# A change to a kernel

A Trainium2 kernel in raw Bass. Each change is traced through the code before it is run; then its result is given, and at the end why.

## The inputs

From the reference program:

~~~python
D_MODEL = 2048
BATCH = 1
SEQ = 256
DEPTH = 1
PLE_DIM = 256
A_HEADS = 16
A_KV_GROUPS = 4
A_REP = A_HEADS // A_KV_GROUPS
HEAD_DIM = 64
A_WIDTH = A_HEADS * HEAD_DIM
A_KV_WIDTH = A_KV_GROUPS * HEAD_DIM
CMP_LEN = 32
CMP_STRIDE = 16
CMP_RATIO = CMP_LEN // CMP_STRIDE
SEL_BLOCK = 64
SEL_TOP_N = 16
WINDOW = 512
Q_BLOCK = 128
FORCE_BONUS = 1000.0
B_WIDTH = D_MODEL // 2
B_GROUPS = 8
B_GROUP_DIM = B_WIDTH // B_GROUPS
B_CHUNK = 128
N_BRANCHES = 2
NEG = -1e30
EPS = 1e-6
IN_SPLITS = [A_WIDTH,
             6 * A_KV_WIDTH,
             3 * A_HEADS,
             A_WIDTH,
             2 * B_WIDTH,
             B_WIDTH,
             N_BRANCHES * D_MODEL]
IN_WIDTH = int(sum(IN_SPLITS))
SPLIT_IDX = [int(c) for c in np.cumsum(IN_SPLITS)[:-1]]
DEPTH_2 = 2
N_META = 16
GRID_W = 64
EPS_2 = 1e-5
N_EVEN = (DEPTH_2 + 1) // 2
N_ODD = DEPTH_2 // 2
SSD_HEAD_DIM = 64
SSD_WIDTH = D_MODEL
SSD_HEADS = SSD_WIDTH // SSD_HEAD_DIM
SSD_GROUPS = 8
SSD_STATE = 128
def setup_inputs(seed=0):
    out = dict(first_inputs(seed))
    for name, value in second_inputs(seed + 1).items():
        if name != "x":
            out[name + "_2"] = value
    return out
def setup_inputs(seed=0):
    import zlib
    import numpy as np
    out = dict(_drawn_inputs(seed))
    spreads = {}
    factors = {'cmp_pe_k': 8.0,
     'cmp_w1_k': 3.673,
     'cmp_w2_k': 3.627,
     'cmp_pe_v': 5.703,
     'ln_v_g': 7.526,
     'ln_v_b': 8.0,
     'sgu_b': 4.974,
     'e_norm_g_2': 3.155,
     'e_conv_b_2': 3.18,
     'e_ssd_norm_g_2': 4.87,
     'e_dw_b_2': 7.323,
     'e_ln_g_2': 8.0,
     'e_ln_b_2': 8.0,
     'o_norm_g_2': 8.0,
     'o_rpb_2': 8.0,
     'final_norm_g_2': 22.166,
     'e_D_2': 37.911}
    for name, (base, spread) in spreads.items():
        noise = np.random.default_rng([zlib.crc32(name.encode()), seed]).standard_normal(out[name].shape)
        drawn = base * np.exp(spread * noise) if base else spread * noise
        out[name] = __import__('jax').numpy.asarray(drawn.astype(out[name].dtype))
    for name, factor in factors.items():
        out[name] = (out[name] * factor).astype(out[name].dtype)
    return out
~~~

## The kernel

This version passes the check below. Parts that the changes do not touch are left out, as marked.

~~~python
from contextlib import ExitStack
import concourse.bass as bass
from concourse import mybir
F = mybir.dt.float32
R = mybir.dt.float32r
ALU = mybir.AluOpType
ACT = mybir.ActivationFunctionType
AX = mybir.AxisListType
ds = bass.ds
P = 128
D = 2048
DT = D // P
S1 = 256
META = 16
T2 = S1 + META
HD = 64
NEG = -1e30
UNITS = 32
HEADS, GROUPS = 16, 4
CMP_LEN, CMP_STRIDE = 32, 16
NC = S1 // CMP_STRIDE - 1
# ... lines 22 to 26 left out
SH, SG, SN = 32, 8, 128
K5, K31 = 5, 31
EPS2 = 1e-5
GRID = 64
# ... lines 31 to 48 left out
SEED = 3
# ... lines 50 to 57 left out
        self.name, self.its, self.chunks, self.pairs, self.c0, self.p0 = name, its, chunks, pairs, c0, p0
        self.end = c0 + chunks
        self.ppi = pairs // its if its else pairs
ST = {}
_c = _p = 0
for _n, _i, _k, _q in _STREAMS:
    ST[_n] = Stream(_n, _i, _k, _q, _c, _p)
# ... lines 65 to 69 left out
KIND = [n if n in NARROW or n == "ple" else "" for n in STREAM_OF]
_SPLITS = [("h1", 4), ("p", 1), ("oa1", 4), ("ob1", 4), ("merged", 4), ("x1", 4), ("h2", 4), ("h2s", 4), ("ya", 4),
           ("yb", 4), ("h3", 4), ("o3", 4)]
SPL = {}
_g = 0
# ... lines 75 to 81 stand in the diff
    for _h in range(2):
# ... lines 83 to 90 stand in the diff
        self.eng, self.sem, self.n = eng, sem, 0
    def do(self, ins):
        ins.then_inc(self.sem, 1)
        self.n += 1
    def sync(self, back=0):
        self.eng.wait_ge(self.sem, self.n - back)
def build(nc, A, out):
    with ExitStack() as ctx:
# ... lines 99 to 101 left out
        def S(name):
            if name not in sems:
                sems[name] = ctx.enter_context(nc.semaphore(name))
            return sems[name]
# ... lines 106 to 112 left out
        ident = sb("ident", [P, P])
        ones = sb("ones", [P, P])
        triF = sb("tri_f", [P, P])
        triB = sb("tri_b", [P, P])
# ... lines 117 to 122 left out
        Dcol = sb("d_cols", [P, DT])
        AN = 20352
        arena = sb("arena", [P, AN])
        ps = ctx.enter_context(nc.psum_tensor("ps", [P, 8, 512], F))
        def ar(off, *dims):
            n = 1
            for d in dims:
                n *= d
            assert off + n <= AN, (off, dims)
            v = arena[:, off:off + n]
            if len(dims) == 1:
                return v
            names = "abcd"[:len(dims)]
            kw = {names[i]: dims[i] for i in range(len(dims))}
            return v.rearrange(f"p ({' '.join(names)}) -> p {' '.join(names)}", **kw)
# ... lines 138 to 192 left out
        GU = ar(0, DT, T2)
        XBC = ar(4352, 32, T2)
        XS = ar(4352, DT, T2)
        ZB2 = ar(8704, DT, T2)
        q = 13056
# ... lines 198 to 222 stand in the diff
        KT = ar(0, DT, T2)
        VO = ar(4352, 3, D)
        QO = ar(10496, DT, S1)
        q = 14592
        BIAS = ar(q, 6, 2, T2)
# ... lines 228 to 237 left out
        bias_dram = nc.dram_tensor("bias_by_column", [SH, GRID, 7, GRID], F, kind="Internal").ap()
        cum_dram = nc.dram_tensor("cum_rows", [2 * SH, T2], F, kind="Internal").ap()
# ... lines 240 to 248 left out
        SRC = {"kvc": (W_in, AW, 0), "qa": (W_in, 0, 0), "qb": (W_in, AW // 2, 0),
# ... lines 250 to 280 left out
        def load_chunk(sp_eng, s, i, dst, src):
# ... lines 282 to 284 left out
            sp_eng.dma_start(dst, src).then_inc(landed[c % RING], 16)
        def load_stream(sp_eng, name, between=None):
            s = ST[name]
            w, col, row = SRC[name]
            per = s.chunks // s.pairs
            for i in range(s.chunks):
                r = row + 8 * (i % per)
                at = col + 256 * (i // per)
                load_chunk(sp_eng, s, i, wide[(s.c0 + i) % RING], w[:, r:r + 8, at:at + 256])
                if between is not None:
                    between(i)
        def split_hi(act, c, n):
            if c >= CHUNKS:
                return
            if n == 0:
                act.wait_ge(landed[c % RING], 16 * (c // RING + 1))
            if c >= 2:
                same = KIND[c] == KIND[c - 2]
                act.wait_ge(half_done, 2 * c + n - 3 if same else 2 * c - 2)
            nc.scalar.activation(half_view(whi[c % 2], c, n), half_view(raw[c % RING], c, n), ACT.Copy).then_inc(hi_ready, 1)
        def split_lo(eng, kind, c, n):
            if c >= CHUNKS or LO[2 * c + n][0] != kind:
                return
            own = nc.vector if kind == "dve" else nc.gpsimd
            eng.wait_ge(hi_ready, 2 * c + n + 1)
            own.tensor_tensor(half_view(wlo[c % 2], c, n), half_view(raw[c % RING], c, n), half_view(whi[c % 2], c, n).bitcast(F),
                              ALU.subtract).then_inc(lo_sem[kind], 1)
        def halves(eng, kind, c):
            for n in range(2):
                if kind == "act":
                    split_hi(eng, c, n)
                else:
                    split_lo(eng, kind, c, n)
# ... lines 318 to 332 left out
        def multiply(pe, s, i, n, NT, off=0, tile0=0, need=None):
            cpp = s.chunks // s.pairs
            c = s.c0 + i
            j = i // cpp
            b = 2 * ((s.p0 + j) % 2)
            if n == 0 and i % cpp == 0 and s.p0 + j >= 2:
                pe.wait_ge(acc_free, s.p0 + j - 1)
            lo_wait(pe, c, n)
            for k in range(8):
                t = tile0 + 8 * (i % cpp) + k
                if need is not None and n == 0 and j == 0:
                    g0, groups = SPL[need]
                    per = 8 * cpp // groups
                    if (t - tile0) % per == 0:
                        pe.wait_ge(ml_ready, g0 + (t - tile0) // per + 1)
                wh = hi8[c % 2][:, k, n * P:(n + 1) * P]
                wl = lo8[c % 2][:, k, n * P:(n + 1) * P]
                xh, xl = MH[:, t, off:off + NT], ML[:, t, off:off + NT]
                o = ps[:, b + n, 0:NT]
                nc.tensor.matmul(o, wh, xh, start=(i % cpp == 0 and k == 0), stop=False)
                nc.tensor.matmul(o, wh, xl, start=False, stop=False)
                mm = nc.tensor.matmul(o, wl, xh, start=False, stop=(i % cpp == cpp - 1 and k == 7))
            mm.then_inc(half_done, 1)
        def stream_pe(pe, name, NT=S1, off=0, tile0=0, need=None, lo=0, hi=None):
            s = ST[name]
            for i in range(lo, s.chunks if hi is None else hi):
                for n in range(2):
                    multiply(pe, s, i, n, NT, off, tile0, need)
# ... lines 361 to 377 left out
        def split_op_act(act, name, src, hi, per, free_at=0, only=None):
# ... lines 379 to 381 left out
            for g in range(n) if only is None else [only]:
                act.wait_ge(src_ready, g0 + g + 1)
                nc.scalar.activation(hi(g), src(g), ACT.Copy).then_inc(mh_ready, 1)
        def split_op_dve(dve, name, src, hi, lo, g):
            g0, n = SPL[name]
            dve.wait_ge(mh_ready, g0 + g + 1)
            nc.vector.tensor_tensor(lo(g), src(g), hi(g).bitcast(F), ALU.subtract).then_inc(ml_ready, 1)
# ... lines 389 to 391 left out
        def op(t, NT, n=4, tile0=0, off=0):
# ... lines 393 to 405 left out
        def lo_scaled(dve, name, src, row, g):
            g0, _ = SPL[name]
            dve.wait_ge(mh_ready, g0 + g + 1)
            for t in range(4 * g, 4 * g + 4):
                x = src(t)
                NT = x.shape[-1]
# ... lines 412 to 414 left out
        def square_pair(act, e, j, src):
            if j >= 3:
                act.wait_ge(sq_used, 7 * e + j - 2)
            nc.scalar.activation(SQZ[:, 0 if j == 0 else 1 + j % 2, :, 0:src.shape[-1]], src, ACT.Square).then_inc(sq_done, 1)
        def sum_pair(dve, e, j, NT):
# ... lines 420 to 422 left out
            nc.vector.tensor_tensor(SQZ[:, 0, :, 0:NT], SQZ[:, 0, :, 0:NT], SQZ[:, 1 + j % 2, :, 0:NT], ALU.add).then_inc(sq_used, 1)
# ... lines 424 to 430 left out
        def _(sp_eng):
            for tt in range(2):
                nc.sync.dma_start(xnat[:, tt], A["x"][0, P * tt:P * tt + P, :]).then_inc(S(f"x_landed_{tt}"), 16)
                if tt == 0:
                    nc.sync.dma_start(NGB, bass.AP(A["norm_g"].tensor, 0, [[0, P], [S1, 8], [1, S1]])).then_inc(S("norm_g_landed"), 16)
# ... lines 436 to 446 left out
            for n in ("upa", "upb", "out1", "pgate", "gv"):
                load_stream(sp_eng, n)
            s = ST["dt"]
            load_chunk(sp_eng, s, 0, raw[s.c0 % RING][:, 0:DT * 64].rearrange("p (t n) -> p t n", t=DT),
                       W_ein[:, :, E_DT:E_ZB])
            for n in ("gg", "xs", "bc"):
                load_stream(sp_eng, n)
            sp_eng.wait_ge(S("cum_rows_ready"), 2)
            for d in range(2):
# ... lines 456 to 469 stand in the diff
                sp_eng.wait_ge(S("bias_used"), max(0, 2 * (H // 2) - 4) + SEED)
                for r in range(2):
                    row = KH - 1 - r
                    src = bass.AP(bias_dram.tensor, H * (GRID * 7 * GRID) + row * GRID,
                                  [[7 * GRID, GRID], [-2 * GRID, 2], [1, KH * GRID]])
                    nc.sync.dma_start(BIAS[GRID * r:GRID * (r + 1), e, :, META:T2], src).then_inc(S(f"bias_landed_{e}"), 16)
            def bias_after(i):
                if i < 4:
                    load_bias(i)
                elif 4 <= i - 3 < SH:
                    load_bias(i - 3)
            s = ST["kq"]
            for i in range(s.chunks):
                r, at = 8 * (i % 2), 256 * (i // 4) + (D if i % 4 < 2 else 0)
# ... lines 484 to 486 left out
            def gain_row(i):
                if i == 0:
                    sp_eng.wait_ge(S("n_pv"), SH + SEED)
                    nc.sync.dma_start(FNG, bass.AP(A["final_norm_g_2"].tensor, 0, [[0, P], [1, D]])).then_inc(S("final_g_landed"), 16)
            load_stream(sp_eng, "o3", between=gain_row)
            for half in range(2):
                for tt in range(2):
                    cols = slice(1024 * half, 1024 * half + 1024)
                    sp_eng.wait_ge(S(("out_by_act", "out_by_dve")[tt]), half + 1)
                    nc.sync.dma_start(out[0, P * tt:P * tt + P, cols], onat[:, tt, cols]).then_inc(S("out_stored"), 16)
            sp_eng.wait_ge(S("out_stored"), 4 * 16)
        @block.gpsimd
        def _(pool):
            g = Steps(pool, S("pool_step"))
            def side(name):
                stream_side(pool, "pool", name)
# ... lines 503 to 521 left out
            for src, r, n in srcs:
                nc.gpsimd.dma_start(PR[r:r + n, :], src).then_inc(S("params_landed"), 16)
# ... lines 524 to 532 left out
            def load_w1(j):
# ... lines 534 to 537 left out
                for half in range(2):
# ... lines 539 to 541 left out
                    nc.gpsimd.dma_start(W2[j][o, HD * half:HD * (half + 1)], A[f"cmp_w2_{nm}"][0]).then_inc(S(f"w1_landed_{nm}"), 16)
# ... lines 543 to 587 left out
            for half in range(2):
                src = bass.AP(A["e_D_2"].tensor, half, [[0, HD], [2, DT]])
# ... lines 590 to 633 left out
        def _(act):
            a = Steps(act, S("act_step"))
            def side(name, evac=None, **kw):
                stream_side(act, "act", name, evac, **kw)
# ... lines 638 to 662 left out
            def hidden_copy(j):
                def extra(i):
# ... lines 665 to 826 left out
            nc.scalar.dma_start(dtb, bass.AP(A["e_dt_bias_2"].tensor, 0, [[0, P], [1, 2 * SH]])).then_inc(S("dt_params"), 16)
            nc.scalar.dma_start(alog, bass.AP(A["e_A_log_2"].tensor, 0, [[0, P], [1, 2 * SH]])).then_inc(S("dt_params"), 16)
# ... lines 829 to 835 left out
            def gg_sigmoid(i):
                if i == 1:
                    softplus_exp()
                if i % 2 == 1:
                    act.wait_ge(acc_free, ST["gg"].p0 + i // 2 + 1)
                    t_ = TMP[:, (ST["gg"].p0 + i // 2) % 2]
                    nc.scalar.activation(t_, t_, ACT.Sigmoid).then_inc(S("gg_sig"), 1)
            def softplus_exp():
                act.wait_ge(S("dtr_ready"), 1)
                act.wait_ge(S("dt_params"), 32)
                nc.scalar.activation(sp[1], sp[0], ACT.Abs).then_inc(S("sp_abs"), 1)
                act.wait_ge(S("sp_abs"), 1)
                nc.scalar.activation(sp[1], sp[1], ACT.Exp, scale=-1.0).then_inc(S("sp_exp"), 1)
                nc.scalar.activation(alog, alog, ACT.Exp).then_inc(S("sp_exp"), 1)
            def h2s_early(i):
# ... lines 851 to 857 stand in the diff
            act.wait_ge(acc_free, ST["bc"].p0)
            def silu_xs(j, par):
# ... lines 860 to 896 stand in the diff
                square_pair(act, 0, j, XS[:, 2 * j:2 * j + 2, :])
            def ya_hi(gq, free_at):
                hi_scaled(act, "ya", lambda t: XS[:, t, :], R_SSD, gq, free_at)
            def z2_pre(i):
                if i % 2 == 0 and i >= 4:
                    ya_square(i // 2 - 2)
                if i == 15:
                    ya_hi(0, ST["z2"].end - 1)
                    ya_hi(1, ST["z2"].end - 1)
# ... lines 906 to 909 left out
            def z2_evac(j, par):
                if j == 0:
                    act.wait_ge(S("y_used"), 2 * SG + SEED)
# ... lines 913 to 945 left out
            def h3_square(j):
                act.wait_ge(acc_free, ST["ob"].p0 + j + 1)
# ... lines 948 to 961 left out
            def vo_copies(tq):
                for kt in range(3):
# ... lines 964 to 966 left out
                    nc.scalar.activation(VO[0:n, kt, 512 * tq:512 * tq + 512], ps[0:n, 4 + i % 4, :],
                                         ACT.Copy).then_inc(S("vo_ready"), 1)
# ... lines 969 to 983 left out
            def pt_copies(U):
                act.wait_ge(S("n_ptpsum"), U + (1 + SEED))
                act.wait_ge(S("n_pv"), U + SEED)
                nc.scalar.activation(PT1, ps[:, 6, :].rearrange("p (e a n) -> p e a n", e=2, a=2), ACT.Copy)
                nc.scalar.activation(PT2[0:META], ps[0:META, 7, 0:S1].rearrange("p (e n) -> p e n", e=2), ACT.Copy).then_inc(S("n_pt"), 1)
# ... lines 989 to 1025 left out
            for half in range(2):
                o = onat[:, 0, 1024 * half:1024 * half + 1024]
                nc.scalar.activation(o, o, ACT.Copy, scale=small[:, 52:53]).then_inc(S("out_by_act"), 1)
        @block.vector
        def _(dve):
            v = Steps(dve, S("dve_step"))
            V = nc.vector
            def side(name, evac=None, **kw):
                stream_side(dve, "dve", name, evac, **kw)
            def one(name, chunks=1):
                for i in range(chunks):
                    halves(dve, "dve", ST[name].c0 + i + 2)
            def tl(j, base=0):
# ... lines 1039 to 1045 stand in the diff
                                       in0=xnat[:, tt, 512 * g_:512 * g_ + 512].rearrange("p (a n) -> p a n", a=2),
                                       scalar=rstd[:, 2 + tt:3 + tt], in1=NGB[:, 2 * g_:2 * g_ + 2, :],
                                       op0=ALU.mult, op1=ALU.mult)
                if tt:
                    ins.then_inc(src_ready, 1)
            def h1_lo(g_):
                dve.wait_ge(mh_ready, g_ + 1)
                V.tensor_tensor(op(ML, S1)(g_), h1_psum(g_), op(MH, S1)(g_).bitcast(F), ALU.subtract).then_inc(ml_ready, 1)
            for tt in range(2):
                dve.wait_ge(S("x_squared"), tt + 1)
                V.tensor_scalar(ms[:, 2 + tt:3 + tt], ms[:, tt:tt + 1], 1.0 / D, EPS1, ALU.mult, ALU.add).then_inc(S("factor_ms"), 1)
# ... lines 1057 to 1083 left out
            def blocks(j):
# ... lines 1085 to 1087 left out
                for half in range(2):
                    src = qkvT[:, 8 + 2 * j + half, :]
# ... lines 1090 to 1126 left out
            def swap_halves(br, t):
                src = qkvT[:, 12 + 4 * br + t, :]
# ... lines 1129 to 1157 left out
            def attn_soft(U):
                b, n, at = U % 2, P * (U % 4 // 2 + 1), P * (U % 4 // 2)
# ... lines 1160 to 1162 left out
                for h in range(2):
                    H = 2 * (U // 4) + h
# ... lines 1165 to 1180 left out
            def attn_take(U):
                i, qb = U // 4, U % 4 // 2
                dve.wait_ge(S("a_pv"), U + 1)
                at = P * (U % 4 // 2)
# ... lines 1185 to 1343 left out
            def r12(i):
# ... lines 1345 to 1347 left out
                V.scalar_tensor_tensor(out=rstd[:, META:T2], in0=ms[:, META:T2], scalar=D * EPS2, in1=ps[:, 4, S1:2 * S1],
                                       op0=ALU.mult, op1=ALU.add).then_inc(S("factor_ms"), 1)
# ... lines 1350 to 1394 left out
            def dt_bias():
# ... lines 1396 to 1401 left out
                dve.sem_inc(S("dtr_ready"), 1)
            def softplus():
                dve.wait_ge(S("sp_exp"), 2)
# ... lines 1405 to 1412 left out
                v.do(V.tensor_scalar(sp[4], sp[3], 1.0 / 19, None, ALU.mult))
                for k in range(8, 0, -1):
                    v.sync()
                    v.do(V.scalar_tensor_tensor(out=sp[4], in0=sp[4], scalar=1.0 / (2 * k + 1), in1=sp[3], op0=ALU.add, op1=ALU.mult))
                v.sync()
                v.do(V.scalar_tensor_tensor(out=sp[4], in0=sp[4], scalar=1.0, in1=sp[2], op0=ALU.add, op1=ALU.mult))
                v.do(V.tensor_scalar(sp[5], sp[0], 0.0, None, ALU.max))
                v.sync()
                v.do(V.scalar_tensor_tensor(out=dtN[:, :, :], in0=sp[4], scalar=2.0, in1=sp[5], op0=ALU.mult, op1=ALU.add))
# ... lines 1422 to 1427 stand in the diff
                x = GU[:, tile, :]
                acc = [ps[:, 6, 0:T2], ps[:, 7, 0:T2]]
                mid = K31 // 2
                def w(tap):
                    return PC[:, tile, R_DW + tap:R_DW + tap + 1]
# ... lines 1433 to 1440 left out
                for n in range(cuts[part], cuts[part + 1]):
                    d = taps[n] - mid
                    lo, hi = max(0, -d), T2 - max(0, d)
# ... lines 1444 to 1457 left out
            def gg_times(j):
                dve.wait_ge(S("gg_sig"), j + 1)
                d = GU[:, tl(j), :]
                V.tensor_tensor(d, d, TMP[:, (ST["gg"].p0 + j) % 2], ALU.mult).then_inc(S("tmp_used"), 1)
            def conv_gg(i):
# ... lines 1463 to 1468 left out
                for k in {2: (0,), 3: (1,), 4: (2, 3), 5: (4,), 6: (5, 6), 7: (7,), 8: (8, 9)}.get(i, (i + 1,) if 9 <= i < 15 else ()):
                    if k % 4 == 0:
                        dve.wait_ge(S("tmp_used"), TMPC["gg"] + k // 8 + 1)
# ... lines 1472 to 1474 left out
            def h2s_early(i):
# ... lines 1476 to 1483 left out
            dve.wait_ge(S("tmp_used"), TMPC["gg"] + 8)
# ... lines 1485 to 1487 left out
            def conv5(name, half):
                def evac(j, par):
                    def col(k, c):
# ... lines 1491 to 1495 left out
                    for tap in (0, 1, 3, 4):
                        d = tap - 2
                        lo, hi = max(0, -d), T2 - max(0, d)
                        for k in range(2):
                            last = tap == 4 and k == 1
                            v.sync(0 if last else 1)
                            ins = V.scalar_tensor_tensor(out=o[k][:, lo:hi], in0=x[k][:, lo + d:hi + d], scalar=col(k, R_CW + 2 * tap + half),
                                                         in1=o[k][:, lo:hi], op0=ALU.mult, op1=ALU.add)
                            if last:
                                ins.then_inc(acc_free, 1)
                            else:
                                v.do(ins)
# ... lines 1508 to 1515 stand in the diff
            v.sync()
            dve.sem_inc(S("conv31_state"), 1)
# ... lines 1518 to 1582 stand in the diff
                lo_scaled(dve, "ya", lambda t: XS[:, t, :], R_SSD, gq)
            def z2_times(j, par):
                times(XS, "z2", T2)(j, par)
                if j % 2 == 1:
                    dve.wait_ge(S("tmp_used"), TMPC["z2"] + j + 1)
                    dve.sem_inc(src_ready, 1)
# ... lines 1589 to 1602 left out
            def ya_scale():
                dve.wait_ge(sq_total, 1)
                V.tensor_scalar(YRS, ps[:, 4, 0:T2], 1.0 / D, EPS2, ALU.mult, ALU.add).then_inc(S("factor_ms"), 1)
# ... lines 1606 to 1608 left out
            def oa_add(j, par):
                V.tensor_tensor(YT, ps[:, pairof(par), 0:T2], YRS.unsqueeze(1).to_broadcast([P, 2, T2]), ALU.mult).then_inc(acc_free, 1)
                dve.wait_ge(acc_free, ST["oa"].p0 + j + 1)
# ... lines 1612 to 1615 left out
            def cf_half(g):
                dve.wait_ge(norm_sq, 4 * cf + g + 1)
                V.tensor_tensor(SQX[:, g % 2, 0:2, :], SQX[:, g % 2, 0:2, :], SQX[:, g % 2, 2:4, :],
                                ALU.add).then_inc(norm_half, 1)
            def cf_steps(i):
                if i == 0:
# ... lines 1622 to 1624 left out
                    dve.sem_inc(S("conv31_state"), 1)
# ... lines 1626 to 1630 left out
                if i in (1, 2):
                    for gq in (2 * i - 2, 2 * i - 1):
                        gu = op(GU, T2)(gq)
                        V.tensor_tensor(gu, gu, ms[:, :].unsqueeze(1).to_broadcast([P, 4, T2]), ALU.subtract).then_inc(S("cf_centred"), 1)
# ... lines 1635 to 1640 left out
                if i == 5:
                    dve.wait_ge(norm_sqfree, 4 * cf + 4)
                    V.tensor_scalar(ms[:, :], ps[:, 4, 0:T2], 1.0 / D, EPS2, ALU.mult, ALU.add).then_inc(norm_ms, 1)
# ... lines 1644 to 1729 left out
                V.tensor_copy(QO[:, G, P * qt:P * qt + P], ps[:, 7, S1 + P * qt:S1 + P * qt + P]).then_inc(S("n_acc"), 1)
# ... lines 1731 to 1764 left out
            def out_gain(j):
# ... lines 1766 to 1768 left out
                at = slice(S1 * j, S1 * j + S1)
# ... lines 1770 to 1786 left out
        def _(pe):
            T = nc.tensor
# ... lines 1789 to 1843 left out
            for qb in range(2):
                for h in range(HEADS):
                    o = HD * (h % 2)
                    at = (HEADS // 2 * qb + h // 2) * NC
# ... lines 1848 to 1895 left out
            def a_sums(U):
                i, qb, branch = U // 4, U % 4 // 2, U % 2
                G, at = i // 2, P * qb
# ... lines 1899 to 1914 left out
            for U in range(UNITS):
# ... lines 1916 to 1918 left out
                nxt, at = (zu, U + 1) if U + 1 < zu.chunks else (mg, 0)
# ... lines 1920 to 1974 left out
            for i in range(2):
# ... lines 1976 to 1978 left out
                for j in range(4):
                    pr = 4 * i + j
                    pe.wait_ge(acc_free, s.p0 + pr - 1)
# ... lines 1982 to 1991 left out
                    if j % 2 == 1:
                        pe.wait_ge(S("ple_psum"), pr + 1)
                        pe.sem_inc(half_done, 1)
# ... lines 1995 to 1999 left out
            T.matmul(ps[:, 5, 0:DT * META], ones[:, :], SQM.rearrange("p t c -> p (t c)"), start=True, stop=True).then_inc(S("x2_sums"), 1)
# ... lines 2001 to 2009 left out
            pe.wait_ge(acc_free, ST["gg"].p0)
# ... lines 2011 to 2015 left out
            pe.wait_ge(S("a_nat_ready"), 1)
            for d in range(2):
                for i in range(3):
                    n = P if i < 2 else META
                    mm = T.matmul(ps[0:SH, 4 + d, 0:T2], aN[0:n, i, SH * d:SH * d + SH], TRI[0:n, d, i, :], start=(i == 0), stop=(i == 2))
                mm.then_inc(S("cum_psum"), 1)
            stream_pe(pe, "xs", NT=T2, need="h2s")
            pe.wait_ge(S("cum_rows_ready"), 2)
            for d in range(2):
                for i in range(3):
                    n = P if i < 2 else META
                    mm = T.transpose(ps[0:n, 4, 64 * i + SH * d:64 * i + SH * d + SH], CF[0:SH, d, P * i:P * i + n], ident[0:SH, 0:SH])
# ... lines 2028 to 2065 stand in the diff
                if i == 0:
                    total_pe(pe, 0, 4, T2)
                if i == 1:
                    pe.wait_ge(S("conv31_state"), 2)
                    T.matmul(ps[:, 5, 0:T2], ones[:, :], CSUM[:, :], start=True, stop=True).then_inc(S("cf_sum"), 1)
                for g in {3: (0, 1), 5: (2, 3)}.get(i, ()):
                    pe.wait_ge(norm_half, 4 * cf + g + 1)
                    for t in range(2):
                        mm = T.matmul(ps[:, 4, 0:T2], ones[:, :], SQX[:, g % 2, t, :], start=(g == 0 and t == 0), stop=(g == 3 and t == 1))
# ... lines 2075 to 2093 left out
            def n_scores(U):
# ... lines 2095 to 2097 left out
                pe.wait_ge(S("bias_used"), U + SEED)
# ... lines 2099 to 2102 left out
            def n_transposes(U):
                b = U % 2
                pe.wait_ge(S("n_norm"), U + 1)
                pe.wait_ge(S("n_pt"), U + SEED)
                pe.wait_ge(S("n_acc"), U + SEED)
# ... lines 2108 to 2113 left out
            def n_sums(U):
                G, qt = U // 2, U % 2
                pe.wait_ge(S("n_pt"), U + (1 + SEED))
# ... lines 2117 to 2175 left out
~~~

## The check

Each version is built for the chip and then run in the instruction-level simulator with its race detector on. The run must end, and the outputs must be finite and agree with the reference within bounds. A version can fail by a data race, a semaphore race, a deadlock, NaN or inf, wrong values, a read of memory that it has not written, or a refusal by the build. The simulator fills memory that was never written with NaN and refuses most reads of bytes that still belong to an earlier tile.

## Change 1, to the kernel above

~~~diff
--- before.py
+++ after.py
@@ -75,7 +75,7 @@
 for _n, _k in _SPLITS:
     SPL[_n] = (_g, _k)
     _g += _k
-LO_ENGINE = {"kvc": "pool", "gg": "pool", "xs": "pool", "bc": "pool", "z2": "pool"}
+LO_ENGINE = {"kvc": "pool", "gg": "pool", "xs": "pool", "bc": "pool", "zb2": "pool", "z2": "pool"}
 LO = []
 _done = {"dve": 0, "pool": 0}
 for _n in STREAM_OF:
@@ -83,8 +83,9 @@
         _who = LO_ENGINE.get(_n, "dve")
         _done[_who] += 1
         LO.append((_who, _done[_who]))
-SSD_COLS = [(0, 0, 0, T2, 0), (0, 1, P, T2, 272), (1, 0, 0, P, 416), (1, 1, 0, 2 * P, 544),
-            (0, 2, 2 * P, T2, 800), (1, 2, 0, T2, 816)]
+SSD_COLS = [(0, 0, 0, T2, 528), (0, 1, P, T2, 384), (1, 0, 0, P, 256), (1, 1, 0, 2 * P, 0),
+            (1, 2, 0, T2, 800), (0, 2, 2 * P, T2, 1072)]
+META_CUT = 512 - T2
 TMPC = {"gg": 0, "z2": 8}
 class Steps:
     def __init__(self, eng, sem):
@@ -198,25 +199,23 @@
         ROWS = ar(q, 2, 2, 2, T2)
         TRI = ar(q, 2, 3, T2)
         q += 2176
-        SEG = ar(q, 2, 1088)
+        SEG = [ar(q, 1088), ar(q + 1088, 1088), ar(19264, 1088)]
         q += 2176
         CBM = ar(q, 1088)
         q += 1088
-        XST = ar(q, 2, T2)
-        BS = ar(q + 2 * T2, T2)
-        q += 3 * T2
         XNAT = ar(q, 3, S1)
-        assert q + 768 <= AN
+        assert q + 768 <= 19264
         CSUM = sb("conv_sum", [P, T2])
         dtN = sb("dt_nat", [P, 3, 2 * SH])
+        LND = dtN
         cN = sb("cum_nat", [P, 3, 2 * SH])
+        LNB = cN
         sp = [ar(15240 + 192 * i, 3, 2 * SH) for i in range(6)]
         aN = ar(15240 + 192 * 6, 3, 2 * SH)
         alog = ar(15240 + 192 * 7, 2 * SH)
         dtb = ar(15240 + 192 * 7 + 64, 2 * SH)
         CF = ar(13056 + 4352, 2, T2)
         TMP = ar(16724, 2, 2, T2)
-        CS = ar(20080, T2)
         SQZ = ar(17812, 3, 2, T2)
         YRS = ar(19444, T2)
         YT = ar(13056, 2, T2)
@@ -456,14 +455,21 @@
                 nc.sync.dma_start(cum_dram[d * SH:(d + 1) * SH, :], CF[0:SH, d, :]).then_inc(S("cum_stored"), 16)
             sp_eng.wait_ge(S("cum_stored"), 32)
             sp_eng.wait_ge(S("tri_free"), 1)
-            def load_rows(G):
-                for hp in range(2):
-                    sp_eng.wait_ge(S("rows_used"), G * 4 + (2 * hp - 2 + SEED))
-                    src = bass.AP(cum_dram.tensor, G * (4 * T2) + hp * 2 * T2,
-                                  [[0, P], [SH * T2, 2], [T2, 2], [1, T2]])
-                    nc.sync.dma_start(ROWS[:, hp], src).then_inc(S(f"rows_landed_{hp}"), 16)
-            load_stream(sp_eng, "zb2", between=lambda i: load_rows(i // 2) if i % 2 else None)
-            for n in ("z2", "oa", "ob", "v"):
+            def load_rows(G, hp):
+                if G > 0:
+                    sp_eng.wait_ge(S("seg_exp"), 4 * G - 2 + 2 * hp)
+                src = bass.AP(cum_dram.tensor, G * (4 * T2) + hp * 2 * T2,
+                              [[0, P], [SH * T2, 2], [T2, 2], [1, T2]])
+                nc.sync.dma_start(ROWS[:, hp], src).then_inc(S(f"rows_landed_{hp}"), 16)
+            def rows_after(i):
+                if i == 0:
+                    load_rows(0, 0)
+                    load_rows(0, 1)
+                elif 5 <= i <= 18:
+                    load_rows((i - 3) // 2, (i + 1) % 2)
+            load_stream(sp_eng, "zb2", between=rows_after)
+            load_stream(sp_eng, "z2", between=lambda i: rows_after(ST["zb2"].chunks + i))
+            for n in ("oa", "ob", "v"):
                 load_stream(sp_eng, n)
             def load_bias(H):
                 e = H % 6
@@ -851,7 +857,12 @@
                 if i == 15:
                     for gq in range(2):
                         split_op_act(act, "h2s", op(H2S, T2), op(MH, T2), 4, ST["gg"].end - 1, only=gq)
-            side("gg", pre=h2s_early, extra=gg_sigmoid)
+            def gg_extra(i):
+                gg_sigmoid(i)
+                if i == 4:
+                    act.wait_ge(S("a_nat_ready"), 1)
+                    nc.scalar.activation(LND[:, :, :], sp[5], ACT.Ln).then_inc(S("sp_exp"), 1)
+            side("gg", pre=h2s_early, extra=gg_extra)
             for gq in range(2, 4):
                 split_op_act(act, "h2s", op(H2S, T2), op(MH, T2), 4, ST["gg"].end, only=gq)
             side("xs")
@@ -860,37 +871,45 @@
                 x = XS[:, 2 * j:2 * j + 2, :]
                 nc.scalar.activation(x, x, ACT.Silu).then_inc(S("xbc_ready"), 1)
             side("bc", silu_xs)
+            def seg_exp(n):
+                h = n % 4
+                act.wait_ge(S("seg_ready"), n + 1)
+                sg, rw = SEG[n % 3], ROWS[:, h // 2, :, h % 2, :]
+                nc.scalar.activation(sg[:, P:656], sg[:, P:656], ACT.Exp)
+                nc.scalar.activation(sg[:, 656:800], rw[:, 0, P:T2], ACT.Exp, bias=LNB[:, 0, n:n + 1])
+                nc.scalar.activation(sg[:, 0:P], rw[:, 1, 0:P], ACT.Exp, bias=LNB[:, 1, SH + n:SH + n + 1])
+                nc.scalar.activation(sg[0:META, 800:1056], rw[0:META, 1, 0:2 * P], ACT.Exp, bias=LNB[0:META, 2, SH + n:SH + n + 1])
+                ins = nc.scalar.activation(sg[0:META, 1056:1088], sg[0:META, 1056:1088], ACT.Exp)
+                ins.then_inc(S("seg_exp"), 1)
+            seg_exp(0)
+            seg_exp(1)
             act.wait_ge(acc_free, ST["zb2"].p0)
             for half in range(2):
                 bc = XBC[:, 16 + 8 * half:24 + 8 * half, :]
                 nc.scalar.activation(bc, bc, ACT.Silu).then_inc(S("xbc_ready"), 1)
-            act.wait_ge(S("xbc_ready"), 10)
             s = ST["zb2"]
             def zb2_to(G):
                 def evac(par):
                     dst = ZB2.rearrange("p (h i) n -> p i h n", h=2)[:, ds(G + 0, 1)].rearrange("p a h n -> p (a h) n")
                     nc.scalar.activation(dst, ps[:, pairof(par), 0:T2], ACT.Copy).then_inc(acc_free, 1)
                 return evac
-            for it in range(SG // 2):
-                for gg in range(2):
-                    G = 2 * it + gg
-                    nc.scalar.activation(BS, XBC[:, ds(G + 16, 1), :].rearrange("p a n -> p (a n)"), ACT.Copy)
-                    nc.scalar.activation(CS, XBC[:, ds(G + 24, 1), :].rearrange("p a n -> p (a n)"), ACT.Copy)
-                    nc.scalar.activation(XST, XS[:, ds(G * 2 + 0, 2), :], ACT.Copy).then_inc(S("staged"), 1)
+            for pr in range(2 * SG):
+                G = pr // 2
+                split_hi(act, s.c0 + pr + 2, 0)
+                if pr > 0:
+                    seg_exp(2 * pr + 1)
+                if pr % 2 == 0:
                     act.wait_ge(S("x_psum"), G + 1)
                     a.do(nc.scalar.activation(XNAT[:, 0:2, :], ps[:, 4, :].rearrange("p (a n) -> p a n", a=2), ACT.Copy))
                     a.do(nc.scalar.activation(XNAT[0:META, 2, :], ps[0:META, 5, 0:S1], ACT.Copy))
                     a.sync()
                     act.sem_inc(S("xnat_ready"), 1)
-                    for h in range(4):
-                        act.wait_ge(S("seg_ready"), G * 4 + (h + 1))
-                        nc.scalar.activation(SEG[:, h % 2, 0:800], SEG[:, h % 2, 0:800], ACT.Exp)
-                        nc.scalar.activation(SEG[0:META, h % 2, 800:1088], SEG[0:META, h % 2, 800:1088], ACT.Exp).then_inc(S("seg_exp"), 1)
-                        if h == 2:
-                            halves(act, "act", s.c0 + 2 * G + 2)
+                split_hi(act, s.c0 + pr + 2, 1)
+                if pr % 2 == 1:
                     pair_wait(act, s, G)
                     zb2_to(G)((s.p0 + G) % 2)
-                    halves(act, "act", s.c0 + 2 * G + 3)
+                if pr < 2 * SG - 1:
+                    seg_exp(2 * pr + 2)
             act.wait_ge(acc_free, ST["z2"].p0)
             def ya_square(j):
                 act.wait_ge(S("tmp_used"), TMPC["z2"] + j + 1)
@@ -1039,7 +1058,7 @@
                 return slice(base + 2 * j, base + 2 * j + 2)
             v.do(V.memset(small[:, :], 0.0))
             v.sync()
-            for n in ("n_acc", "rows_used"):
+            for n in ("n_acc",):
                 dve.sem_inc(S(n), SEED)
             def h1_scale(tt, g_):
                 ins = V.scalar_tensor_tensor(out=hnat[:, tt, 512 * g_:512 * g_ + 512].rearrange("p (a n) -> p a n", a=2),
@@ -1422,6 +1441,7 @@
                 v.sync()
                 v.do(V.scalar_tensor_tensor(out=aN, in0=dtN[:, :, :], scalar=-1.0, in1=alog.unsqueeze(1).to_broadcast([P, 3, 2 * SH]),
                                             op0=ALU.mult, op1=ALU.mult))
+                v.do(V.tensor_scalar(sp[5], dtN[:, :, :], 1e-38, None, ALU.max))
                 v.sync()
                 dve.sem_inc(S("a_nat_ready"), 1)
             def conv31(tile, part):
@@ -1508,8 +1528,9 @@
                 return evac
             side("xs", conv5("xs", 0), extra=conv_tile(4))
             dve.wait_ge(S("cn_psum"), 1)
-            v.do(V.tensor_copy(cN[:, 0:2, :], ps[:, 4, 0:128].rearrange("p (a n) -> p a n", a=2)))
-            v.do(V.tensor_copy(cN[0:META, 2, :], ps[0:META, 4, 128:192]))
+            dve.wait_ge(S("sp_exp"), 3)
+            v.do(V.tensor_tensor(LNB[:, 0:2, :], LND[:, 0:2, :], ps[:, 4, 0:128].rearrange("p (a n) -> p a n", a=2), ALU.subtract))
+            v.do(V.tensor_tensor(LNB[0:META, 2, :], LND[0:META, 2, :], ps[0:META, 4, 128:192], ALU.subtract))
             v.sync()
             dve.sem_inc(S("tri_free"), 1)
             side("bc", conv5("bc", 1), extra=conv_tile(8))
@@ -1518,65 +1539,68 @@
             dve.wait_ge(acc_free, ST["zb2"].p0)
             v.sync()
             dve.wait_ge(S("d_landed"), 32)
-            def seg(G, h):
-                b, hp = h % 2, h // 2
-                dve.wait_ge(S(f"rows_landed_{hp}"), G * 16 + 16)
-                dve.wait_ge(S("y_psum"), G * 4 + (h - 1 + SEED))
-                for i, (d, st, lo, hi, at) in enumerate(SSD_COLS):
+            def seg(n):
+                G, h = n // 4, n % 4
+                if h % 2 == 0:
+                    dve.wait_ge(S(f"rows_landed_{h // 2}"), 16 * G + 16)
+                if n >= 3:
+                    dve.wait_ge(S("y_psum"), n - 2 + SEED)
+                for d, st, lo, hi, at in SSD_COLS:
+                    m = P if st < 2 else META
+                    f = (P * st, P * st + m) if hi - lo > P + META else (lo, hi)
+                    col = SH * d + n
+                    ins = V.tensor_scalar(SEG[n % 3][0:m, at + f[0] - lo:at + f[1] - lo], ROWS[0:m, h // 2, d, h % 2, f[0]:f[1]],
+                                          LNB[0:m, st, col:col + 1], LND[0:m, st, col:col + 1], ALU.add, ALU.min)
+                ins.then_inc(S("seg_ready"), 1)
+            def weigh(n):
+                dve.wait_ge(S("seg_exp"), n + 1)
+                for m, lo, hi in ((P, 0, 800), (META, 800, 1088)):
+                    sg = SEG[n % 3][0:m, lo:hi]
+                    ins = V.tensor_tensor(sg, sg, CBM[0:m, lo:hi], ALU.mult)
+                ins.then_inc(S("w_ready"), 1)
+            def y_tile(pr):
+                dve.wait_ge(S("y_psum"), 2 * pr + 2 + SEED)
+                xt = XS[:, pr, :]
+                V.scalar_tensor_tensor(out=xt, in0=xt, scalar=Dcol[:, pr:pr + 1], in1=ps[:, 4 + pr % 2, 0:T2],
+                                       op0=ALU.mult, op1=ALU.add).then_inc(S("y_used"), 1)
+            def masked_cb(G):
+                dve.wait_ge(S("cb_psum"), G + 1)
+                if G > 0:
+                    dve.wait_ge(S("w_ready"), 4 * G)
+                for d, st, lo, hi, at in SSD_COLS:
                     n = P if st < 2 else META
-                    ins = V.tensor_scalar(SEG[0:n, b, at:at + hi - lo], ROWS[0:n, hp, d, h % 2, lo:hi],
-                                          cN[0:n, st, ds(G * 4 + (SH * d + h), 1)], 0.0, ALU.subtract, ALU.min)
-                ins.then_inc(S("seg_ready"), 1)
-            def weigh(G, h, cols=SSD_COLS):
-                b = h % 2
-                if cols[0] == SSD_COLS[0]:
-                    dve.wait_ge(S("seg_exp"), G * 4 + (h + 1))
-                    dve.sem_inc(S("rows_used"), 1)
-                for i, (d, st, lo, hi, at) in enumerate(cols):
-                    n = P if st < 2 else META
-                    sg = SEG[0:n, b, at:at + hi - lo]
-                    ins = V.scalar_tensor_tensor(out=sg, in0=sg, scalar=dtN[0:n, st, ds(G * 4 + (SH * d + h), 1)],
-                                                 in1=CBM[0:n, at:at + hi - lo], op0=ALU.mult, op1=ALU.mult)
-                if cols[-1] == SSD_COLS[-1]:
-                    ins.then_inc(S("w_ready"), 1)
-            def y_tile(G, k):
-                dve.wait_ge(S("y_psum"), G * 4 + (2 * k + 2 + SEED))
-                t = ds(G * 2 + k, 1)
-                xt = XS[:, t, :].rearrange("p a n -> p (a n)")
-                V.scalar_tensor_tensor(out=xt, in0=xt, scalar=Dcol[:, t], in1=ps[:, 4 + k, 0:T2],
-                                       op0=ALU.mult, op1=ALU.add).then_inc(S("y_used"), 1)
-            dve.wait_ge(S("xbc_ready"), 10)
-            for it in range(SG // 2):
-                for gg in range(2):
-                    G = 2 * it + gg
-                    seg(G, 0)
-                    seg(G, 1)
-                    def masked_cb(cols):
-                        for d, st, lo, hi, at in cols:
-                            n = P if st < 2 else META
-                            dlo, dn = P * st, n
-                            src = ps[0:n, (6, 7, 5)[st], :]
-                            m = (triF, triB)[d]
-                            if hi - lo > dn:
-                                rest = (lo + dn, hi) if d == 0 else (lo, dlo)
-                                V.tensor_copy(CBM[0:n, at + rest[0] - lo:at + rest[1] - lo], src[:, rest[0]:rest[1]])
-                            v.do(V.tensor_tensor(CBM[0:n, at + dlo - lo:at + dlo - lo + dn], src[:, dlo:dlo + dn], m[0:n, 0:dn], ALU.mult))
-                        v.sync()
-                    dve.wait_ge(S("cb_psum"), G * 2 + 1)
-                    masked_cb(SSD_COLS[0:4])
-                    weigh(G, 0, SSD_COLS[0:4])
-                    dve.wait_ge(S("cb_psum"), G * 2 + 2)
-                    masked_cb(SSD_COLS[4:6])
-                    weigh(G, 0, SSD_COLS[4:6])
-                    weigh(G, 1)
-                    seg(G, 2)
-                    seg(G, 3)
-                    halves(dve, "dve", ST["zb2"].c0 + 2 * G + 2)
-                    weigh(G, 2)
-                    weigh(G, 3)
-                    y_tile(G, 0)
-                    y_tile(G, 1)
-                    halves(dve, "dve", ST["zb2"].c0 + 2 * G + 3)
+                    m = (triF, triB)[d]
+                    src, o = ps[0:n, 6 + min(st, 1), :], 0
+                    if st == 2:
+                        o = T2 - META_CUT
+                        if d == 1:
+                            v.do(V.tensor_copy(CBM[0:n, at:at + META_CUT], ps[0:n, 6, T2:T2 + META_CUT]))
+                            v.do(V.tensor_copy(CBM[0:n, at + META_CUT:at + 2 * P], src[:, o + META_CUT:o + 2 * P]))
+                    elif hi - lo > n:
+                        r = (lo + n, hi) if d == 0 else (lo, P * st)
+                        v.do(V.tensor_copy(CBM[0:n, at + r[0] - lo:at + r[1] - lo], src[:, r[0]:r[1]]))
+                    dlo = P * st
+                    v.do(V.tensor_tensor(CBM[0:n, at + dlo - lo:at + dlo - lo + n], src[:, o + dlo:o + dlo + n], m[0:n, 0:n], ALU.mult))
+                v.sync()
+            seg(0)
+            seg(1)
+            seg(2)
+            masked_cb(0)
+            weigh(0)
+            for pr in range(2 * SG):
+                if pr > 0:
+                    seg(2 * pr + 1)
+                    y_tile(pr - 1)
+                    if pr < 2 * SG - 1:
+                        seg(2 * pr + 2)
+                split_lo(dve, "dve", ST["zb2"].c0 + pr + 2, 0)
+                weigh(2 * pr + 1)
+                split_lo(dve, "dve", ST["zb2"].c0 + pr + 2, 1)
+                if pr % 2 == 1 and pr < 2 * SG - 1:
+                    masked_cb(pr // 2 + 1)
+                if pr < 2 * SG - 1:
+                    weigh(2 * pr + 2)
+            y_tile(2 * SG - 1)
             dve.wait_ge(S("y_used"), 2 * SG + SEED)
             V.memset(TAB[0:SH], 0.0).then_inc(S("tab_zeroed"), 1)
             def ya_lo(gq):
@@ -2028,38 +2052,51 @@
             mm.then_inc(S("cn_psum"), 1)
             stream_pe(pe, "bc", NT=T2)
             s = ST["zb2"]
-            for it in range(SG // 2):
-                for gg in range(2):
-                    G = 2 * it + gg
-                    multiply(pe, s, 2 * G, 0, T2)
-                    pe.wait_ge(S("staged"), G + 1)
-                    if G == 0:
-                        pe.wait_ge(S("conv31_state"), 1)
-                    def cb(i):
-                        n = P if i < 2 else META
-                        return T.matmul(ps[0:n, (6, 7, 5)[i], 0:T2], BS[:, P * i:P * i + n], CS, start=True, stop=True)
-                    cb(0)
-                    cb(1).then_inc(S("cb_psum"), 1)
-                    pe.wait_ge(S("y_used"), G * 2 + SEED)
-                    for i in range(3):
-                        n = P if i < 2 else META
-                        for k in range(2):
-                            o = ps[0:n, 4, 256 * i + P * k:256 * i + P * k + P] if i < 2 else ps[0:n, 5, P * k:P * k + P]
-                            mm = T.transpose(o, XST[:, k, P * i:P * i + n], ident[:, :])
-                    mm.then_inc(S("x_psum"), 1)
+            def beside(i, n):
+                if i < s.chunks:
+                    multiply(pe, s, i, n, T2)
+                else:
+                    multiply(pe, ST["z2"], 0, n, T2)
+            def cb_sums(G):
+                bt, ct = XBC[:, 16 + G, :], XBC[:, 24 + G, :]
+                for i in range(2):
+                    T.matmul(ps[:, 6 + i, 0:T2], bt[:, P * i:P * i + P], ct, start=True, stop=True)
+                T.matmul(ps[0:META, 6, T2:T2 + META_CUT], bt[:, 2 * P:T2], ct[:, 0:META_CUT], start=True, stop=True)
+                T.matmul(ps[0:META, 7, T2:2 * T2 - META_CUT], bt[:, 2 * P:T2], ct[:, META_CUT:T2], start=True, stop=True).then_inc(S("cb_psum"), 1)
+            def x_turned(G):
+                pe.wait_ge(S("y_used"), G * 2 + SEED)
+                for i in range(3):
+                    n = P if i < 2 else META
+                    for k in range(2):
+                        o = ps[0:n, 4, 256 * i + P * k:256 * i + P * k + P] if i < 2 else ps[0:n, 5, P * k:P * k + P]
+                        mm = T.transpose(o, XS[:, 2 * G + k, P * i:P * i + n], ident[:, :])
+                mm.then_inc(S("x_psum"), 1)
+            multiply(pe, s, 0, 0, T2)
+            pe.wait_ge(S("xbc_ready"), 10)
+            pe.wait_ge(S("conv31_state"), 1)
+            cb_sums(0)
+            for pr in range(2 * SG):
+                G = pr // 2
+                multiply(pe, s, pr, 1, T2)
+                if pr % 2 == 0:
+                    x_turned(G)
+                beside(pr + 1, 0)
+                if pr % 2 == 0:
                     pe.wait_ge(S("xnat_ready"), G + 1)
-                    cb(2).then_inc(S("cb_psum"), 1)
-                    for h in range(4):
-                        for i in {0: (1,), 2: (2, 3)}.get(h, ()):
-                            multiply(pe, s, 2 * G + i // 2, i % 2, T2)
-                        pe.wait_ge(S("w_ready"), G * 4 + (h + 1))
-                        o = HD * (h % 2)
-                        for i, (d, st, lo, hi, at) in enumerate(SSD_COLS):
-                            n = P if st < 2 else META
-                            mm = T.matmul(ps[o:o + HD, 4 + h // 2, lo:hi], XNAT[0:n, st, HD * h:HD * h + HD], SEG[0:n, h % 2, at:at + hi - lo],
-                                          start=(i == 0), stop=(i == len(SSD_COLS) - 1))
-                        mm.then_inc(S("y_psum"), 1)
-            stream_pe(pe, "z2", NT=T2)
+                elif G + 1 < SG:
+                    cb_sums(G + 1)
+                pe.wait_ge(S("w_ready"), 2 * pr + 2)
+                for i, (d, st, lo, hi, at) in enumerate(SSD_COLS):
+                    n = P if st < 2 else META
+                    for b in range(2):
+                        h = 2 * (pr % 2) + b
+                        mm = T.matmul(ps[HD * b:HD * b + HD, 4 + pr % 2, lo:hi], XNAT[0:n, st, HD * h:HD * h + HD],
+                                      SEG[(2 * pr + b) % 3][0:n, at:at + hi - lo],
+                                      start=(i == 0), stop=(i == len(SSD_COLS) - 1))
+                        if i == len(SSD_COLS) - 1:
+                            mm.then_inc(S("y_psum"), 1)
+            multiply(pe, ST["z2"], 0, 1, T2)
+            stream_pe(pe, "z2", NT=T2, lo=1)
             cf = NORM["cf"]
             for i in range(ST["oa"].chunks):
                 stream_pe(pe, "oa", NT=T2, need="ya", lo=i, hi=i + 1)
~~~

### Trace

1. The hunks in order.
 - `LO_ENGINE` gives zb2's low halves to Pool.
 - `SSD_COLS` gets a new layout, and `META_CUT` = 240.
 - Arena: `SEG` becomes three buffers, `XST`, `BS` and `CS` go, `LND` aliases `dtN`, and `LNB` aliases `cN`.
 - SP: `load_rows(G, hp)` waits `seg_exp`, spread over zb2 and z2 chunks.
 - ACT: Ln in `gg_extra`, `seg_exp(n)` with bias operands, and the pr loop.
 - DVE: `rows_used` seed dropped, `sp[5]` floor, `LNB` subtraction, new `seg`/`weigh`/`y_tile`/`masked_cb`.
 - PE: `cb_sums`, `x_turned`, `beside`, paired y matmuls, z2 chunk 0 pulled forward.

2. Arena sums. q goes 13056 (`ROWS`) to 15232; `SEG[0]` is 15232..16320, `SEG[1]` 16320..17408, `CBM` 17408..18496, `XNAT` 18496..19264, `SEG[2]` 19264..20352 = AN. These are disjoint and the assertion holds with equality. `SEG[2]` overlaps `SQZ` and `YRS`. Their ya use starts behind `z2_evac`'s wait on `y_used` 2*SG+SEED, which follows every y matmul. That aliasing is ordered.

3. Column coverage. The widths place (1,1) at 0..256, (1,0) 256..384, (0,1) 384..528, (0,0) 528..800, (1,2) 800..1072 and (0,2) 1072..1088. `seg` writes 528..656, 384..528, 256..384 and 128..256, thus 128..656, plus 1056..1088 on 16 partitions. `seg_exp` fills 656..800, 0..128 and 800..1056 from `ROWS` with `LNB` bias. Does `weigh` read an unwritten byte? Its ranges 0..800 and 800..1088 are exactly the union.

4. `CBM` and PSUM. `cb_sums` writes bank 6 columns 0..272 and 272..512, and bank 7 columns 0..272 and 272..304. `masked_cb` at st=2 uses o=32: copies 240 columns from bank 6, then bank 7 columns 272..288, then the diagonal 288..304. These match C columns 0..240, 240..256 and 256..272. A later `start=True` clears bits, not data, as the Trainium skill's PSUM page states, so completed single-matmul results remain.

5. Could `cb_sums(G+1)` overwrite banks 6 and 7 while DVE reads? PE at pr=2G waited `w_ready` 4G+2; DVE counted that after `masked_cb(G)` and its `v.sync()`. `CBM` itself is rewritten after `w_ready` 4(G+1), so all four earlier weighs are finished. No overlap remains.

6. `ZB2` aliases `XBC` tiles 16..31, and the staging copies are gone. `zb2_to(G)` overwrites tiles 16+G and 24+G on ACT after `pair_wait(act, s, G)`, named for the pair whose last half is chunk 2G+1. `cb_sums(G)` issues at PE pr=2G-1, before `multiply(pe, s, 2G+1, 1)`. Matmuls complete in program order on the TensorE page, so `half_done` covers the read. `x_turned(G)` likewise precedes the y matmuls whose `y_psum` lets `y_tile` rewrite `XS`.

7. `SEG` ring. `seg(3)` waits `y_psum` 1+SEED, the completion of head 0, before rewriting slot 0; `seg(31)` waits 29+SEED, head 28, slot 1. ACT's writes follow `seg_ready`, so they inherit that order. In the paired y matmuls b=0 and b=1 write partitions 0..63 and 64..127, separate quadrants, each starting with full 272 columns.

8. Banks 4 and 5. `x_turned(G)` waits `y_used` 2G+SEED, tile 2G-1 read out. Y matmuls wait `xnat_ready`, after ACT's copies and `a.sync()`. `XNAT` is rewritten only after `x_psum`, behind the preceding PE reads.

9. `ROWS` reuse. (G,0) waits `seg_exp` 4G-2 and (G,1) waits 4G: the exact heads using the old half. i=5..18 gives (1,0),(1,1),…,(7,0),(7,1), and i=0 loads both of group 0. Landing waits are 16G+16 on each half. DVE's read ends before its `seg_ready`, hence before `seg_exp`.

10. Can the row loads deadlock? At DVE pr=1, `seg(4)` needs the load after zb2 chunk 5. That chunk needs a ring slot; `RING`'s value is left out. With four slots, chunk 1 suffices, and it is split before `multiply(pe, s, 1, 1)` opens PE pr=1. Generally `seg(2pr+2)` at odd or even pr needs chunk pr+4, whose slot frees once chunk pr is split, before PE pr's opening multiply. Pr=14 needs z2 chunk 2, freed by chunk 14. Fewer slots would close a cycle, but no printed line shows that value.

11. Run the rest of pr=0. PE multiplies (0,0), waits `xbc_ready` 10. ACT first runs `seg_exp(0)` and `seg_exp(1)`, satisfied by DVE's opening segs, then two Silus. DVE's `masked_cb(0)` afterwards meets `cb_psum` 1. ACT's `split_hi` of chunk 2 needs (0,0), its second half (0,1), both before `xnat_ready` is needed. `seg_exp(2)` has `seg(2)`. At pr=1, `seg(3)`, `y_tile(0)` and `seg(4)` precede `weigh(3)`, so `w_ready` reaches 4. At pr=2, `y_tile(1)` supplies `y_used` for `x_turned(1)`. At pr=15, z2 (0,0) needs zb2 pair 6, evacuated at ACT pr=13. Then z2 (0,1) and lo=1 finish the sequence once each; splits reach zb2.c0+17, as the old halves did.

12. Pool. All zb2 low halves now carry kind "pool", so DVE's `split_lo` calls return. Pool's stream calls are left out. `stream_side(pool, "pool", name)` is generic, and the two z2 chunks split ahead already belonged to Pool. No printed line shows a missing zb2 side.

13. New logarithm. `sp[5]` is written before the `v.sync()` that precedes `a_nat_ready`; ACT then overwrites `dtN` after both DVE readers finished. DVE waits `sp_exp` 3 before using `LND`, and `v.sync()` follows the `LNB` writes. The earlier `sp_exp` wait at 2 cannot be met by the third increment, since Ln needs its result. The placement of `softplus()` within gg is left out; ACT has already split ahead by i=4.

14. Values. exp(min(row + ln dt - c, ln dt)) equals dt*exp(min(row - c, 0)), so dropping the dt multiply in `weigh` is consistent. The unclamped pieces are all off the diagonal on the decaying side, the same sign the clamp expected. 1e-38 is subnormal, but only dt below it would depend on it.

15. The two pointer scalars are both fp32, a legal pair on the VectorE page; GpSimd gets only SBUF operands. The riskiest new access is `cb_sums` reading `XBC` that `zb2_to` overwrites, closed by `pair_wait(act, s, G)`. Residual doubt is the ring size and Pool's hidden loop. The forecast is a pass.

Verdict before the run: it passes the check (chance of passing: 80 in 100).

### Result

The version passed the check.

## Why change 1 passed

A near version produced NaN or inf:

~~~text
NonfiniteError: dt.float32@arena_set+13056:[[20352, 128], [1, 272]]_acted has 4278 nonfinite elements, 12.287454044117647%
~~~

From that version to this one (the hunks that bear on the fault; 4 others are left out):

~~~diff
--- before.py
+++ after.py
@@ -87,5 +87,4 @@
             (1, 2, 0, T2, 800), (0, 2, 2 * P, T2, 1072)]
 META_CUT = 512 - T2
-EXP_MAX = 1e30
 TMPC = {"gg": 0, "z2": 8}
 class Steps:
@@ -874,15 +873,13 @@
             side("bc", silu_xs)
             def seg_exp(n):
-                G, h = n // 4, n % 4
-                if h % 2 == 0:
-                    act.wait_ge(S(f"rows_landed_{h // 2}"), 16 * G + 16)
-                if n >= 3:
-                    act.wait_ge(S("y_psum"), n - 2 + SEED)
-                for d, st, lo, hi, at in SSD_COLS:
-                    m = P if st < 2 else META
-                    ins = nc.scalar.activation(SEG[n % 3][0:m, at:at + hi - lo], ROWS[0:m, h // 2, d, h % 2, lo:hi], ACT.Exp,
-                                               bias=LNB[0:m, st, SH * d + n:SH * d + n + 1])
+                h = n % 4
+                act.wait_ge(S("seg_ready"), n + 1)
+                sg, rw = SEG[n % 3], ROWS[:, h // 2, :, h % 2, :]
+                nc.scalar.activation(sg[:, P:656], sg[:, P:656], ACT.Exp)
+                nc.scalar.activation(sg[:, 656:800], rw[:, 0, P:T2], ACT.Exp, bias=LNB[:, 0, n:n + 1])
+                nc.scalar.activation(sg[:, 0:P], rw[:, 1, 0:P], ACT.Exp, bias=LNB[:, 1, SH + n:SH + n + 1])
+                nc.scalar.activation(sg[0:META, 800:1056], rw[0:META, 1, 0:2 * P], ACT.Exp, bias=LNB[0:META, 2, SH + n:SH + n + 1])
+                ins = nc.scalar.activation(sg[0:META, 1056:1088], sg[0:META, 1056:1088], ACT.Exp)
                 ins.then_inc(S("seg_exp"), 1)
-            act.wait_ge(S("tri_free"), 1)
             seg_exp(0)
             seg_exp(1)
@@ -1543,9 +1540,22 @@
             v.sync()
             dve.wait_ge(S("d_landed"), 32)
+            def seg(n):
+                G, h = n // 4, n % 4
+                if h % 2 == 0:
+                    dve.wait_ge(S(f"rows_landed_{h // 2}"), 16 * G + 16)
+                if n >= 3:
+                    dve.wait_ge(S("y_psum"), n - 2 + SEED)
+                for d, st, lo, hi, at in SSD_COLS:
+                    m = P if st < 2 else META
+                    f = (P * st, P * st + m) if hi - lo > P + META else (lo, hi)
+                    col = SH * d + n
+                    ins = V.tensor_scalar(SEG[n % 3][0:m, at + f[0] - lo:at + f[1] - lo], ROWS[0:m, h // 2, d, h % 2, f[0]:f[1]],
+                                          LNB[0:m, st, col:col + 1], LND[0:m, st, col:col + 1], ALU.add, ALU.min)
+                ins.then_inc(S("seg_ready"), 1)
             def weigh(n):
                 dve.wait_ge(S("seg_exp"), n + 1)
                 for m, lo, hi in ((P, 0, 800), (META, 800, 1088)):
                     sg = SEG[n % 3][0:m, lo:hi]
-                    ins = V.scalar_tensor_tensor(out=sg, in0=sg, scalar=EXP_MAX, in1=CBM[0:m, lo:hi], op0=ALU.min, op1=ALU.mult)
+                    ins = V.tensor_tensor(sg, sg, CBM[0:m, lo:hi], ALU.mult)
                 ins.then_inc(S("w_ready"), 1)
             def y_tile(pr):
~~~

The easiest place to break is the exponential ahead of the mask. In the diagonal blocks the columns on the anti-causal side carry `row - c` of growing sign. `CBM` multiplies them by zero only after `Exp`, and an inf there trips the finite check.

The line that holds is in `seg`: `LNB[0:m, st, col:col + 1], LND[0:m, st, col:col + 1], ALU.add, ALU.min`. It caps each exponent at ln dt before ACT sees it. `f` selects the clamped part: 0..128 of the (0,0) block, 128..256 of (1,1), 256..272 of (1,2), and the other three blocks whole. `seg_exp` feeds raw `ROWS` to `Exp` only for 128..272, 0..128 and 0..256, all on the decaying side.

The near version put every whole block of `SSD_COLS` straight from `ROWS` through `Exp` with `LNB` as bias, and capped afterwards with `EXP_MAX` in `weigh`. Its message names `_acted` data at arena 13056 with 272 columns, the base of `ROWS`. That is likely the (0,0) block of a head with `n % 4` equal to 0. 4278 of 128 × 272 = 34816 is the printed 12.287 percent. The `ALU.min` in that version's `weigh` comes after the activation, and the message names the activated data, so that cap came too late for the check.

On a chip. No chip run of this version is shown, and a pass in the simulator leaves that open.

The trace in hindsight. The forecast was right. Step 14 decided it: the clamped formula and "all off the diagonal on the decaying side" are what keep `Exp` finite. But it treats the clamp as value agreement and never says that an uncapped diagonal block would overflow before `CBM` masks it; step 15 ranks `cb_sums` against `zb2_to` as riskiest instead.

Step 10 rests on the left-out `RING` and the left-out wait in `load_chunk`; its "Fewer slots would close a cycle" is a guess. Step 12 rests on Pool's left-out loop and step 13 on where `softplus()` is called. The pass settles that this version ends in the simulator with the real values, not what other ring sizes would do (not run).

To carry over. When a change moves or drops a clamp around an exponential whose unwanted half is masked later, check block by block that the exponent is bounded before the activation, since a cap on its result comes after the inf that the simulator reports.
